# A change to a kernel

A Trainium2 kernel in Tile. Each change is traced through the code before it is run; then its result is given, and at the end why.

## The inputs

From the reference program:

~~~python
D_MODEL = 1024
BATCH = 1
SEQ = 256
DEPTH = 1
N_MEM = 256
CONV_CH = D_MODEL
CONV_WIDTH = 31
N_HEADS = 8
HEAD_DIM = D_MODEL // N_HEADS
ATTN_W = N_HEADS * HEAD_DIM
IDX_HEADS = 8
IDX_DIM = 64
TOPK_MAX = 256
Q_BLOCK = 128
X_HEADS = 4
X_HEAD_DIM = 128
X_W = X_HEADS * X_HEAD_DIM
D_FF = 4 * D_MODEL
EPS = 1e-6
IN_SIZES = (CONV_CH, CONV_CH, ATTN_W, ATTN_W, ATTN_W, IDX_HEADS * IDX_DIM, IDX_DIM, IDX_HEADS, D_MODEL, D_MODEL)
IN_WIDTH = sum(IN_SIZES)
kernel_name = "hybrid_conformer_dsa_gated_block"
_drawn_inputs = setup_inputs
def setup_inputs(seed: int = 0) -> dict:
    key = jax.random.key(seed)
    ks = jax.random.split(key, 24)
    f32 = jnp.float32
    def w(k, shape, fan_in):
        return jax.random.normal(k, shape, f32) * (fan_in ** -0.5)
    def gain(k, shape):
        return 1.0 + 0.02 * jax.random.normal(k, shape, f32)
    def bias(k, shape):
        return 0.02 * jax.random.normal(k, shape, f32)
    return {
        "x": jax.random.normal(ks[0], (BATCH, SEQ, D_MODEL), f32),
        "mem": jax.random.normal(ks[1], (BATCH, N_MEM, D_MODEL), f32),
        "norm_mix_g": gain(ks[2], (DEPTH, D_MODEL)),
        "w_in": w(ks[3], (DEPTH, D_MODEL, IN_WIDTH), D_MODEL),
        "b_gate": bias(ks[4], (DEPTH, 2 * D_MODEL)),
        "conv_w": w(ks[5], (DEPTH, CONV_WIDTH, CONV_CH), CONV_WIDTH),
        "conv_b": bias(ks[6], (DEPTH, CONV_CH)),
        "conv_ln_g": gain(ks[7], (DEPTH, CONV_CH)),
        "conv_ln_b": bias(ks[8], (DEPTH, CONV_CH)),
        "w_conv_out": w(ks[9], (DEPTH, CONV_CH, D_MODEL), CONV_CH),
        "w_attn_out": w(ks[10], (DEPTH, ATTN_W, D_MODEL), ATTN_W),
        "w_mix_out": w(ks[11], (DEPTH, D_MODEL, D_MODEL), D_MODEL),
        "norm_x_g": gain(ks[12], (DEPTH, D_MODEL)),
        "norm_mem_g": gain(ks[13], (DEPTH, D_MODEL)),
        "wx_q": w(ks[14], (DEPTH, D_MODEL, X_W), D_MODEL),
        "wx_kv": w(ks[15], (DEPTH, D_MODEL, 2 * X_W), D_MODEL),
        "wx_o": w(ks[16], (DEPTH, X_W, D_MODEL), X_W),
        "norm_ffn_g": gain(ks[17], (DEPTH, D_MODEL)),
        "w_ff1": w(ks[18], (DEPTH, D_MODEL, D_FF), D_MODEL),
        "w_ff2": w(ks[19], (DEPTH, D_FF, D_MODEL), D_FF),
        "norm_final_g": gain(ks[20], (D_MODEL,)),
    }
def setup_inputs(seed=0):
    import zlib
    import numpy as np
    out = dict(_drawn_inputs(seed))
    spreads = {}
    factors = {'norm_mix_g': 3.263,
     'b_gate': 8.0,
     'conv_b': 3.866,
     'conv_ln_g': 7.228,
     'conv_ln_b': 8.0,
     'norm_x_g': 8.0,
     'norm_mem_g': 8.0,
     'norm_ffn_g': 9.772,
     'norm_final_g': 8.86}
    for name, (base, spread) in spreads.items():
        noise = np.random.default_rng([zlib.crc32(name.encode()), seed]).standard_normal(out[name].shape)
        drawn = base * np.exp(spread * noise) if base else spread * noise
        out[name] = __import__('jax').numpy.asarray(drawn.astype(out[name].dtype))
    for name, factor in factors.items():
        out[name] = (out[name] * factor).astype(out[name].dtype)
    return out
~~~

## The kernel

This version passes the check below.

~~~python
from contextlib import ExitStack
import concourse.bass as bass
import concourse.tile as tile
from concourse import mybir
from concourse.masks import make_identity
from concourse._compat import with_exitstack
F32 = mybir.dt.float32
F32R = mybir.dt.float32r
BF16 = mybir.dt.bfloat16
AF = mybir.ActivationFunctionType
ALU = mybir.AluOpType
AX = mybir.AxisListType
PSUM = bass.MemoryType.PSUM
P = 128
D = 1024
S = 256
KT = D // P
EPS = 1e-6
TAPS = 31
NH = 8
HD = 128
XH = 4
K_TOP = 64
IDX_SCALE = float((8 ** -0.5) * (64 ** -0.5))
ATT_SCALE = float(HD ** -0.5)
NEG_FILL = -1.0e38
NEG_TAKEN = -3.4e38
NEG_BIAS = -1.0e30
STREAM = (
    [("conv", i) for i in range(4)]
    + [("qi", i) for i in range(2)]
    + [("ki", 0)]
    + [("conv", i) for i in range(4, 8)]
    + [("gc", i) for i in range(4)]
    + [("ga", i) for i in range(4)]
    + [("v", i) for i in range(4)]
    + [(n, i) for i in range(4) for n in ("q", "k")]
    + [("xk", i) for i in range(2)]
    + [("ao", i) for i in range(4)]
    + [("xv", i) for i in range(2)]
    + [("co", i) for i in range(4)]
    + [("mix", i) for i in range(4)]
    + [("xq", i) for i in range(2)]
    + [("xo", i) for i in range(2)]
    + [("f1", 0), ("f1", 1)]
    + [(n, i) for i in range(14) for n, i in (("f1", i + 2), ("f2", i))]
    + [("f2", 14), ("f2", 15)]
)
INDEX = {c: n for n, c in enumerate(c for c in STREAM if c[0] != "ki")}
NK = 72
N_CHUNK = KT * S
HALVES = 6
EARLY = (3,)
WHOLE = (("conv", 0), )
class Counted:
    def __init__(self, engine, price):
        self.engine, self.price, self.total = engine, price, 0.0
    def __getattr__(self, name):
        fn = getattr(self.engine, name)
        def call(*args, **kwargs):
            out = kwargs["out"] if "out" in kwargs else args[0]
            n = 1
            for d in out.shape[1:]:
                n *= d
            self.total += self.price(n, args, kwargs)
            return fn(*args, **kwargs)
        return call
def pe_price(n, args, kwargs):
    return n / 2.4 * (1 if args[1].dtype == F32R else 4) + 3
def dve_price(n, args, kwargs):
    pointer = any(isinstance(a, bass.AP) and a.shape[-1] == 1 for a in list(args[2:]) + list(kwargs.values()))
    return n / 0.96 + (125 if pointer else 70)
@with_exitstack
def block_kernel(ctx, tc, x, xt, mem, memt, wst, wki, vecs, convw, out):
    nc = tc.nc
    ctx.enter_context(tc.manual_schedule())
    pe = Counted(nc.tensor, pe_price)
    dve = Counted(nc.vector, dve_price)
    act = nc.scalar.activation
    cst = ctx.enter_context(tc.tile_pool(name="cst", bufs=1))
    big = ctx.enter_context(tc.tile_pool(name="big", bufs=1))
    raws = ctx.enter_context(tc.tile_pool(name="raws", bufs=3))
    highs = ctx.enter_context(tc.tile_pool(name="highs", bufs=HALVES))
    lows = ctx.enter_context(tc.tile_pool(name="lows", bufs=HALVES))
    work = ctx.enter_context(tc.tile_pool(name="work", bufs=2))
    small = ctx.enter_context(tc.tile_pool(name="small", bufs=4))
    psum = ctx.enter_context(tc.tile_pool(name="psum", bufs=2, space=PSUM))
    def t8(name, dt=F32, shape=(P, KT, S)):
        return big.tile(list(shape), dt, tag="t8", bufs=12, name=name)
    def w2(name, dt=F32, shape=(P, 512)):
        return work.tile(list(shape), dt, tag="w2", bufs=8, name=name)
    def bank(tag, bufs, name):
        return psum.tile([P, 512], F32, tag=tag, bufs=bufs, name=name)
    def ps_mm(name):
        return bank("mm", 2, name)
    def ps_acc(name):
        return bank("acc", 4, name)
    def ps_aux(name):
        return bank("aux", 2, name)
    prepared, whole = {}, {}
    nload = [0]
    high_jobs, low_jobs = [], []
    def load(parts=1):
        if nload[0] >= len(STREAM):
            return
        c = nload[0]
        nload[0] += 1
        key = STREAM[c]
        raw = t8(f"raw{c}", F32, (P, N_CHUNK)) if c in EARLY else raws.tile([P, N_CHUNK], F32, tag="raw", name=f"raw{c}")
        n = KT * NK if key[0] == "ki" else N_CHUNK
        src = wki if key[0] == "ki" else wst[INDEX[key]]
        for q in range(parts):
            ns = slice(q * n // parts, (q + 1) * n // parts)
            nc.sync.dma_start(raw[:, ns], src[:, ns])
        if key in WHOLE:
            whole[key] = raw.rearrange("p (k n) -> p k n", k=2 * KT)
            return
        parts = 1 if key[0] == "ki" else 2
        for q in range(parts):
            ns = slice(q * n // parts, (q + 1) * n // parts)
            high_jobs.append(lambda ns=ns, q=q, last=q == parts - 1: high(key, c, raw, ns, q, last))
    def high(key, c, raw, ns, q, last):
        n = ns.stop - ns.start
        hi = highs.tile([P, N_CHUNK // 2], F32R, tag="hi", name=f"hi{c}_{q}")[:, :n]
        lo = lows.tile([P, N_CHUNK // 2], F32R, tag="lo", name=f"lo{c}_{q}")[:, :n]
        act(hi, raw[:, ns], AF.Copy)
        def low():
            dve.tensor_tensor(out=lo, in0=raw[:, ns], in1=hi.bitcast(F32), op=ALU.subtract)
            prepared[(*key, q)] = (hi, lo)
            if last and c not in EARLY:
                load()
        low_jobs.append(low)
    def split_high():
        if high_jobs and nsplit[0] - nused[0] < HALVES - 1:
            nsplit[0] += 1
            high_jobs.pop(0)()
    def split_low():
        if low_jobs:
            low_jobs.pop(0)()
    nsplit, nused = [0], [0]
    def weights(kind, i, half, kt):
        key = (kind, i, half)
        while key not in prepared:
            split_high()
            split_low()
        nused[0] += 1
        return [w.rearrange("p (k n) -> p k n", k=kt) for w in prepared.pop(key)]
    chains, fill, turn, done = [], [], [0], []
    def split_ahead():
        split_low()
        split_high()
    def tick():
        for c in list(chains):
            if next(c, "end") == "end":
                chains.remove(c)
        while (len(fill) > 1 or (fill and (len(done) > 5 or nused[0] < 5))) and dve.total < pe.total:
            fill_one()
        dve.total = max(dve.total, pe.total - 2000)
    def fill_one():
        q = fill[turn[0] % min(2, len(fill))]
        turn[0] += 1
        q.pop(0)()
        if not q:
            fill.remove(q)
    def finish(chain):
        while chain in chains:
            tick()
    def start(gen):
        chains.append(gen)
        return gen
    def split(hi, lo, src):
        act(hi, src, AF.Copy)
        dve.tensor_tensor(out=lo, in0=src, in1=hi.bitcast(F32), op=ALU.subtract)
    def mm3(ps, ah, al, bh, bl, start, stop):
        pe.matmul(ps, ah, bh, start=start, stop=False)
        pe.matmul(ps, ah, bl, start=False, stop=False)
        pe.matmul(ps, al, bh, start=False, stop=stop)
    def tile_b(ps, w, x2, kts=range(KT)):
        ps = ps[: w[0].shape[2]]
        for kt in kts:
            mm3(ps[:, :S], w[0][:, kt, :], w[1][:, kt, :], x2[0][:, kt, :], x2[1][:, kt, :], kt == 0, kt == KT - 1)
    def form_b(kind, i, x2, after):
        for ct in range(2):
            w = weights(kind, i, ct, KT)
            split_ahead()
            ps = ps_mm(f"ps_{kind}{i}{ct}")
            tile_b(ps, w, x2)
            after(2 * i + ct, ps[:, :S])
            tick()
    def form_b_late(kind, i, x2, after, late=1):
        ws, banks = [], []
        for ct in range(2):
            ws.append(weights(kind, i, ct, KT))
            split_ahead()
            banks.append(ps_mm(f"ps_{kind}{i}{ct}")[:, :S])
            tile_b(banks[ct], ws[ct], x2, range(KT - late))
        for ct in range(2):
            tile_b(banks[ct], ws[ct], x2, range(KT - late, KT))
            after(2 * i + ct, banks[ct])
            tick()
    def copy_to(dst):
        return lambda ct, ps: act(dst[:, ct, :], ps, AF.Copy)
    x_rm = t8("x_rm", F32, (P, 2, D))
    for rb in range(2):
        nc.sync.dma_start(x_rm[:, rb, :], x[rb * P : (rb + 1) * P, :])
    vec = cst.tile([P, 80], F32, name="vec")
    nc.gpsimd.dma_start(vec, vecs)
    bgc, bga, cvb, lng, lnb, g_mix, g_mem, g_x, g_ffn, g_out = (vec[:, 8 * j : 8 * j + 8] for j in range(10))
    cw = cst.tile([P, KT, TAPS], F32, name="cw")
    for parts in (2, 2, 1):
        load(parts)
    nc.sync.dma_start(cw, convw.rearrange("p (k t) -> p k t", k=KT))
    for c in EARLY:
        load()
    zero = w2("zero")
    nc.vector.memset(zero, 0.0)
    zero_r = cst.tile([P, 512], F32R, name="zero_r")
    nc.vector.tensor_copy(zero_r, zero)
    ident = cst.tile([P, P], F32, name="ident")
    make_identity(nc, ident)
    half = cst.tile([P, 2], F32, name="half")
    nc.gpsimd.memset(half, -0.5)
    onesd = cst.tile([P, P], F32, name="onesd")
    nc.gpsimd.memset(onesd, 1.0 / D)
    kiz = cst.tile([P, 2, S], F32, name="kiz")
    nc.gpsimd.memset(kiz, 0.0)
    nc.scalar.activation(half, half, AF.Sigmoid, bias=0.0, scale=0.0)
    nc.gpsimd.memset(half, -0.5)
    ps = ps_aux("ps_warm")
    for j in range(10):
        nc.tensor.matmul(ps, zero_r[:, :P], zero_r, start=True, stop=True)
    def power(ms, name):
        rs = small.tile([P, 2], F32, tag="rs", name=f"rs_{name}")
        nc.gpsimd.tensor_tensor(out=rs, in0=ms, in1=half, op=ALU.pow)
        return rs
    def row_square(src, rb, ss):
        junk = w2(f"junk_{src.name if hasattr(src, 'name') else ''}{rb}", BF16, (P, D))
        act(junk, src[:, rb, :], AF.Square, accum_out=ss[:, rb : rb + 1])
    def rsqrt(sums, name):
        ps = ps_aux(f"ps_{name}")
        for rb in range(2):
            pe.matmul(ps[:, 2 * rb : 2 * rb + 2], sums[:, rb * P : rb * P + P], onesd[:, :2], start=True, stop=True)
        ms = small.tile([P, 2], F32, tag="ms", name=f"ms_{name}")
        dve.tensor_scalar(ms, ps[:, :4].rearrange("p (r t) -> p r t", r=2)[:, :, 0], EPS, None, ALU.add)
        return power(ms, name)
    def spread(cols, name):
        ps = ps_aux(f"ps_{name}")
        for rb in range(2):
            pe.transpose(ps[:, rb * P : rb * P + P], cols[:, rb : rb + 1].to_broadcast([P, P]), ident)
        return ps[:, :S]
    def scaled_parts(hi, lo, src, gain):
        act(hi, src, AF.Copy, scale=gain)
        dve.scalar_tensor_tensor(out=lo, in0=src, scalar=gain, in1=hi.bitcast(F32), op0=ALU.mult, op1=ALU.subtract)
    n2 = t8("n_h", F32R), t8("n_l", F32R)
    n_f = t8("n_f")
    ss = small.tile([P, 2], F32, tag="ss", name="ss_n")
    ptn = [ps_acc(f"pt_n{c}") for c in range(4)]
    for rb in range(2):
        row_square(x_rm, rb, ss)
    for rb in range(2):
        ms = small.tile([P, 1], F32, tag="ms1", name=f"ms_n{rb}")
        dve.tensor_scalar(ms, ss[:, rb : rb + 1], 1.0 / D, EPS, ALU.mult, ALU.add)
        rs = small.tile([P, 1], F32, tag="rs1", name=f"rs_n{rb}")
        nc.gpsimd.tensor_tensor(out=rs, in0=ms, in1=half[:, 0:1], op=ALU.pow)
        dve.tensor_scalar(x_rm[:, rb, :], x_rm[:, rb, :], rs[:, 0:1], None, ALU.mult)
        for kt in range(KT):
            pe.transpose(ptn[kt // 2][:, (kt % 2) * S + rb * P : (kt % 2) * S + rb * P + P],
                         x_rm[:, rb, kt * P : kt * P + P], ident)
    for kt in range(KT):
        act(n_f[:, kt, :], ptn[kt // 2][:, (kt % 2) * S : (kt % 2) * S + S], AF.Copy, scale=g_mix[:, kt : kt + 1])
    for c in range(4):
        cs = slice(2 * c, 2 * c + 2)
        split(n2[0][:, cs, :], n2[1][:, cs, :], n_f[:, cs, :])
    split_high()
    split_low()
    split_high()
    pe.total = dve.total = 0.0
    mem2 = t8("mem_h", F32R), t8("mem_l", F32R)
    rs_m = cst.tile([P, 2], F32, name="rs_m")
    mrb = cst.tile([P, S], F32, name="mrb")
    def memory():
        mem_rm = t8("mem_rm", F32, (P, 2, D))
        mem_t = t8("mem_t")
        nc.sync.dma_start(mem_rm, mem.rearrange("(r p) d -> p r d", p=P))
        nc.sync.dma_start(mem_t, memt)
        yield
        yield
        yield
        ss = small.tile([P, 2], F32, tag="ss", name="ss_m")
        for rb in range(2):
            row_square(mem_rm, rb, ss)
            yield
        dve.tensor_scalar(ss, ss, 1.0 / D, EPS, ALU.mult, ALU.add)
        nc.gpsimd.tensor_tensor(out=rs_m, in0=ss, in1=half, op=ALU.pow)
        yield
        act(mrb, spread(rs_m, "mrb"), AF.Copy)
        for kt in range(KT):
            scaled_parts(mem2[0][:, kt, :], mem2[1][:, kt, :], mem_t[:, kt, :], g_mem[:, kt : kt + 1])
            yield
    u = t8("u")
    acc = t8("acc")
    usum = cst.tile([P, S], F32, tag="sums", bufs=2, name="usum")
    def tap(t, s):
        def go():
            j = TAPS - 1 - s
            if s == 0:
                act(acc[:, t, :], u[:, t, :], AF.Identity, scale=cw[:, t, j : j + 1], bias=cvb[:, t : t + 1])
            else:
                dve.scalar_tensor_tensor(out=acc[:, t, s:], in0=u[:, t, : S - s], scalar=cw[:, t, j : j + 1],
                                         in1=acc[:, t, s:], op0=ALU.mult, op1=ALU.add)
            if s == TAPS - 1:
                done.append(t)
                if len(done) == KT:
                    start(layer_norm())
                if len(done) > 1:
                    nc.gpsimd.tensor_tensor(out=usum, in0=usum if len(done) > 2 else acc[:, done[0], :],
                                            in1=acc[:, t, :], op=ALU.add)
        return go
    def conv_tile(i, half):
        key = ("conv", i)
        w = weights("conv", i, half, KT) if key not in WHOLE else None
        split_ahead()
        ps = ps_mm(f"ps_conv{i}{half}")
        if w:
            tile_b(ps, w, n2)
        else:
            for kt in range(KT):
                pe.matmul(ps[:, :S], whole[key][:, half * KT + kt, :], n_f[:, kt, :], start=kt == 0, stop=kt == KT - 1)
        return ps
    def conv_in(i):
        psg = conv_tile(i, 0)
        sg = w2(f"sg{i}", F32, (P, S))
        act(sg, psg[:, :S], AF.Sigmoid)
        tick()
        psa = conv_tile(i, 1)
        dve.tensor_tensor(out=u[:, i, :], in0=psa[:, :S], in1=sg, op=ALU.mult)
        tick()
        tap(i, 0)()
        fill.append([tap(i, s) for s in range(1, TAPS)])
        if ("conv", i) in WHOLE:
            load()
    for i in range(4):
        conv_in(i)
        if i == 1:
            start(memory())
    qi_t = t8("qi_t", F32, (P, 4, S))
    for i in range(2):
        form_b("qi", i, n2, copy_to(qi_t))
    wk = weights("ki", 0, 0, KT)
    split_ahead()
    ps = ps_mm("ps_ki")
    tile_b(ps, wk, n2)
    for j in range(2):
        act(kiz[j * 64 : j * 64 + 64, j, :], ps[:64, :S], AF.Copy)
    wi_t = w2("wi_t", F32, (P, S))
    act(wi_t[64:NK, :], ps[64:NK, :S], AF.Copy, scale=IDX_SCALE)
    tick()
    wi = cst.tile([P, 2, 8], F32, name="wi")
    bias = [cst.tile([P, P * (qb + 1)], F32, name=f"bias{qb}") for qb in range(2)]
    def causal(t, qb, value):
        tail = t[:, qb * P :]
        nc.gpsimd.affine_select(out=tail, in_=tail, pattern=[[-1, P]], compare_op=ALU.is_ge, fill=value,
                                base=0, channel_multiplier=1)
    def choose(qb, score):
        def turn(r):
            def go():
                m8 = small.tile([P, 8], F32, tag="m8", name=f"m8_{qb}_{r}")
                dve.max(out=m8, in_=score)
                dve.match_replace(out=score, in_to_replace=m8, in_values=score, imm_value=NEG_TAKEN)
            return go
        def mask():
            dve.tensor_scalar(bias[qb], score, -3.3e38, NEG_BIAS, ALU.is_gt, ALU.mult)
            causal(bias[qb], qb, NEG_BIAS)
        return [turn(r) for r in range(K_TOP // 8)] + [mask]
    def index_scores():
        ps = ps_aux("ps_wi")
        for rb in range(2):
            pe.transpose(ps[:, rb * 8 : rb * 8 + 8], wi_t[64:NK, rb * P : rb * P + P], ident[64:NK, 64:NK])
        dve.tensor_copy(wi, ps[:, :16].rearrange("p (r h) -> p r h", r=2))
        for qb in range(2):
            nk = P * (qb + 1)
            score = cst.tile([P, nk], F32, name=f"score{qb}")
            for hp in range(4):
                ps = ps_acc(f"ps_idx{qb}{hp}").rearrange("p (j n) -> p j n", j=2)
                pe.matmul(ps[:, :, :nk], qi_t[:, hp, qb * P : qb * P + P], kiz[:, :, :nk], start=True, stop=True)
                rl = w2(f"rl{qb}{hp}", F32, (P, 2, S))
                act(rl[:, :, :nk], ps[:, :, :nk], AF.Relu)
                yield
                for j in range(2):
                    h = 2 * hp + j
                    if h == 0:
                        dve.tensor_scalar(score, rl[:, j, :nk], wi[:, qb, 0:1], None, ALU.mult)
                    else:
                        dve.scalar_tensor_tensor(out=score, in0=rl[:, j, :nk], scalar=wi[:, qb, h : h + 1], in1=score,
                                                 op0=ALU.mult, op1=ALU.add)
            causal(score, qb, NEG_FILL)
            yield
            fill.insert(0, choose(qb, score))
    start(index_scores())
    for i in range(4, 8):
        conv_in(i)
    gc_t, ga_t = t8("gc_t"), t8("ga_t")
    for kind, dst, b in (("gc", gc_t, bgc), ("ga", ga_t, bga)):
        for i in range(4):
            form_b(kind, i, n2,
                   lambda ct, ps: act(dst[:, ct, :], ps, AF.Sigmoid, bias=b[:, ct : ct + 1]))
    def form_a(kind, hf, x2, dst, scale):
        accs = [ps_acc(f"ps_{kind}{hf}{rb}") for rb in range(2)]
        for q in range(4):
            wh, wl = weights(kind, 2 * hf + q // 2, q % 2, 2)
            split_ahead()
            for rb in range(2):
                rows = slice(rb * P, rb * P + P)
                for k in range(2):
                    kt = 2 * q + k
                    mm3(accs[rb], x2[0][:, kt, rows], x2[1][:, kt, rows], wh[:, k, :], wl[:, k, :],
                        kt == 0, kt == KT - 1)
                if q == 3:
                    act(dst[:, rb, hf * 512 : hf * 512 + 512], accs[rb], AF.Copy, scale=scale[rb])
            tick()
    v_rm = t8("v_rm", F32, (P, 2, D))
    for hf in range(2):
        form_a("v", hf, n2, v_rm, (1.0, 1.0))
    u2 = []
    table = small.tile([P, 1], F32, tag="table", name="table")
    nc.gpsimd.memset(table, 0.0)
    def layer_norm():
        u2.extend((t8("u_h", F32R), t8("u_l", F32R)))
        yield
        yield
        mub = ps_acc("ps_mub")[:, :S]
        pe.matmul(mub, onesd, usum, start=True, stop=True)
        mub_s = w2("mub_s", F32, (P, S))
        act(mub_s, mub, AF.Copy)
        yield
        mub = mub_s.unsqueeze(1).to_broadcast([P, 2, S])
        vs = w2("vs", F32, (P, 2, S))
        pairs = [slice(2 * c, 2 * c + 2) for c in range(4)]
        for c, cs in enumerate(pairs):
            dve.tensor_tensor(out=acc[:, cs, :], in0=acc[:, cs, :], in1=mub, op=ALU.subtract)
            sq = vs if c == 0 else w2(f"sq_vr{c}", F32, (P, 2, S))
            act(sq, acc[:, cs, :], AF.Square)
            if c > 1:
                dve.tensor_tensor(out=vs, in0=vs, in1=before, op=ALU.add)
            before = sq
            if c % 2:
                yield
        dve.tensor_tensor(out=vs, in0=vs, in1=before, op=ALU.add)
        dve.tensor_tensor(out=vs[:, 0, :], in0=vs[:, 0, :], in1=vs[:, 1, :], op=ALU.add)
        yield
        yield
        rs = rsqrt(vs[:, 0, :], "vr")
        yield
        while len(headed) < NH:
            yield
        act(table, table, AF.Silu)
        rsb = w2("rsb", F32, (P, S))
        act(rsb, spread(rs, "rsb"), AF.Copy)
        yield
        rsb = rsb.unsqueeze(1).to_broadcast([P, 2, S])
        for c, cs in enumerate(pairs):
            dve.tensor_tensor(out=acc[:, cs, :], in0=acc[:, cs, :], in1=rsb, op=ALU.mult)
            for t in (2 * c, 2 * c + 1):
                act(acc[:, t, :], acc[:, t, :], AF.Silu, scale=lng[:, t : t + 1], bias=lnb[:, t : t + 1])
            if c > 0:
                parts_of(pairs[c - 1])
            if c % 2:
                yield
        parts_of(pairs[3])
    def parts_of(cs):
        dve.tensor_copy(u2[0][:, cs, :], acc[:, cs, :])
        dve.tensor_tensor(out=u2[1][:, cs, :], in0=acc[:, cs, :], in1=u2[0][:, cs, :].bitcast(F32), op=ALU.subtract)
    o2 = t8("o_h", F32R), t8("o_l", F32R)
    parts = (slice(0, P), slice(P, 3 * P))
    def head(h, q, k):
        yield
        ps = ps_aux(f"ps_s{h}")
        pe.matmul(ps[:, 0:P], q[:, 0:P], k[:, 0:P], start=True, stop=True)
        pe.matmul(ps[:, P : 3 * P], q[:, P:S], k, start=True, stop=True)
        t = w2(f"att_t{h}", F32, (P, 3 * P))
        mx = small.tile([P, 2], F32, tag="mx", name=f"mx{h}")
        sm = small.tile([P, 2], F32, tag="sm", name=f"sm{h}")
        for qb in range(2):
            dve.tensor_tensor_reduce(out=t[:, parts[qb]], in0=ps[:, parts[qb]], in1=bias[qb], scale=1.0,
                                     scalar=-3.0e38, op0=ALU.add, op1=ALU.max, accum_out=mx[:, qb : qb + 1])
        dve.tensor_scalar(mx, mx, -ATT_SCALE, None, ALU.mult)
        yield
        p = w2(f"att_p{h}", F32, (P, 3 * P))
        for qb in range(2):
            act(p[:, parts[qb]], t[:, parts[qb]], AF.Exp, bias=mx[:, qb : qb + 1], scale=ATT_SCALE,
                accum_out=sm[:, qb : qb + 1])
        yield
        dve.reciprocal(sm, sm)
        yield
        for qb in range(2):
            act(p[:, parts[qb]], p[:, parts[qb]], AF.Copy, scale=sm[:, qb : qb + 1])
        yield
        pt = ps_aux(f"ps_pt{h}")
        for j in range(3):
            pe.transpose(pt[:, j * P : j * P + P], p[:, j * P : j * P + P], ident)
        ptr = w2(f"ptr{h}", F32, (P, 3 * P))
        act(ptr, pt[:, : 3 * P], AF.Copy)
        yield
        po = ps_acc(f"ps_o{h}")
        hs = slice(h * HD, h * HD + HD)
        pe.matmul(po[:, 0:P], v_rm[:, 0, hs], ptr[:, 0:P], start=True, stop=True)
        pe.matmul(po[:, P:S], v_rm[:, 0, hs], ptr[:, P : 2 * P], start=True, stop=False)
        pe.matmul(po[:, P:S], v_rm[:, 1, hs], ptr[:, 2 * P : 3 * P], start=False, stop=True)
        split(o2[0][:, h, :], o2[1][:, h, :], po[:, :S])
        headed.append(h)
    heads, headed = [], []
    def qk(name):
        return big.tile([P, 2, S], F32, tag="qk", bufs=4, name=name)
    for i in range(4):
        q, k = qk(f"q{i}"), qk(f"k{i}")
        form_b("q", i, n2, lambda ct, ps: act(q[:, ct % 2, :], ps, AF.Copy))
        def after_k(ct, ps):
            act(k[:, ct % 2, :], ps, AF.Copy)
            heads.append(start(head(ct, q[:, ct % 2, :], k[:, ct % 2, :])))
        form_b("k", i, n2, after_k)
    kv = t8("kv", F32, (P, 2, XH * S))
    kx = kv[:, 0, :].rearrange("p (h n) -> p h n", h=XH)
    vx = kv[:, 1, :].rearrange("p (r n) -> p r n", r=2)
    for i in range(2):
        form_b("xk", i, mem2,
               copy_to(kx))
    for c in heads:
        finish(c)
    ya = t8("ya")
    for i in range(4):
        form_b("ao", i, o2, copy_to(ya))
    form_a("xv", 0, mem2, vx, (rs_m[:, 0:1], rs_m[:, 1:2]))
    while fill:
        fill_one()
    while chains:
        tick()
    h_t = t8("h_t")
    nc.sync.dma_start(h_t, xt)
    m2 = t8("mix_h", F32R), t8("mix_l", F32R)
    low_due = []
    def gated(ct, ps):
        dve.tensor_tensor(out=gc_t[:, ct, :], in0=ps, in1=gc_t[:, ct, :], op=ALU.mult)
        dve.tensor_tensor(out=gc_t[:, ct, :], in0=gc_t[:, ct, :], in1=ga_t[:, ct, :], op=ALU.add)
        act(m2[0][:, ct, :], gc_t[:, ct, :], AF.Copy)
        if low_due:
            low_due.pop()()
        low_due.append(lambda: dve.tensor_tensor(out=m2[1][:, ct, :], in0=gc_t[:, ct, :],
                                                 in1=m2[0][:, ct, :].bitcast(F32), op=ALU.subtract))
        if ct < KT - 1:
            gate_branch(ct + 1)
    def gate_branch(ct):
        dve.tensor_tensor(out=ga_t[:, ct, :], in0=ya[:, ct, :], in1=ga_t[:, ct, :], op=ALU.mult)
    gate_branch(0)
    for i in range(4):
        form_b("co", i, u2, gated)
    low_due.pop()()
    class Squares:
        def __init__(self, name):
            self.name, self.due, self.sums = name, [], w2(f"sums_{name}", F32, (P, 2, S))
        def pair(self, ct):
            src = h_t[:, ct : ct + 2, :]
            if ct == 0:
                act(self.sums, src, AF.Square)
                return
            sq = w2(f"sq_{self.name}{ct}", F32, (P, 2, S))
            act(sq, src, AF.Square)
            if ct < KT - 2:
                self.due.append(lambda: dve.tensor_tensor(out=self.sums, in0=self.sums, in1=sq, op=ALU.add))
            else:
                self.last = sq
        def add(self):
            if self.due:
                self.due.pop()()
        def rsqrt(self, ps):
            self.add()
            for src, first in ((self.sums, True), (self.last, False)):
                for rb in range(2):
                    for j in range(2):
                        pe.matmul(ps[rb], src[:, j, rb * P : rb * P + P], onesd[:, :2], start=first and j == 0,
                                  stop=not first and j == 1)
            ms = small.tile([P, 2], F32, tag="ms", name=f"ms_{self.name}")
            for rb in range(2):
                dve.tensor_scalar(ms[:, rb : rb + 1], ps[rb][:, 0:1], EPS, None, ALU.add)
            return power(ms, self.name)
    def residual(x2, g):
        def go(ct, ps):
            if ct == 3:
                dve.tensor_tensor(out=kx, in0=kx, in1=mrb.unsqueeze(1).to_broadcast([P, XH, S]), op=ALU.mult)
            dve.tensor_tensor(out=h_t[:, ct, :], in0=ps, in1=h_t[:, ct, :], op=ALU.add)
            scaled_parts(x2[0][:, ct, :], x2[1][:, ct, :], h_t[:, ct, :], g[:, ct : ct + 1])
            if ct % 2 == 1:
                sq_x.pair(ct - 1)
            else:
                sq_x.add()
        return go
    sq_x = Squares("cx")
    c2 = t8("cx_h", F32R), t8("cx_l", F32R)
    for i in range(4):
        (form_b_late if i == 0 else form_b)("mix", i, m2, residual(c2, g_x))
    sc = small.tile([P, 2], F32, tag="sc", name="sc")
    nsc = small.tile([P, 2], F32, tag="nsc", name="nsc")
    ox2 = t8("ox_h", F32R, (P, XH, S)), t8("ox_l", F32R, (P, XH, S))
    qx = t8("qx", F32, (P, XH, S))
    def cross_scale():
        rs = sq_x.rsqrt([ps_acc(f"ps_cx{rb}")[:, :2] for rb in range(2)])
        yield
        dve.tensor_scalar(sc, rs, ATT_SCALE, None, ALU.mult)
        dve.tensor_scalar(nsc, rs, -ATT_SCALE, None, ALU.mult)
    def cross_head(h):
        yield
        ps = ps_acc(f"ps_xs{h}").rearrange("p (r n) -> p r n", r=2)
        for rb in range(2):
            pe.matmul(ps[:, rb, :], qx[:, h, rb * P : rb * P + P], kx[:, h, :], start=True, stop=True)
        mx = small.tile([P, 2], F32, tag="mx", name=f"xmx{h}")
        dve.tensor_reduce(out=mx, in_=ps, axis=AX.X, op=ALU.max)
        dve.tensor_tensor(out=mx, in0=mx, in1=nsc, op=ALU.mult)
        sm = small.tile([P, 2], F32, tag="sm", name=f"xsm{h}")
        p = w2(f"xp{h}", F32, (P, 2, S))
        for rb in range(2):
            act(p[:, rb, :], ps[:, rb, :], AF.Exp, bias=mx[:, rb : rb + 1], scale=sc[:, rb : rb + 1],
                accum_out=sm[:, rb : rb + 1])
        yield
        dve.reciprocal(sm, sm)
        for rb in range(2):
            dve.tensor_scalar(p[:, rb, :], p[:, rb, :], sm[:, rb : rb + 1], None, ALU.mult)
        yield
        pt = ps_aux(f"ps_xpt{h}").rearrange("p (k n) -> p k n", k=2)
        for rb in range(2):
            for kb in range(2):
                pe.transpose(pt[:, kb, rb * P : rb * P + P], p[:, rb, kb * P : kb * P + P], ident)
        ptr = w2(f"xptr{h}", F32, (P, 2, S))
        act(ptr, pt, AF.Copy)
        yield
        po = ps_aux(f"ps_xo{h}")
        for kb in range(2):
            pe.matmul(po[:, :S], vx[:, kb, h * HD : h * HD + HD], ptr[:, kb, :], start=kb == 0, stop=kb == 1)
        split(ox2[0][:, h, :], ox2[1][:, h, :], po[:, :S])
    heads = []
    def after_xq(ct, ps):
        act(qx[:, ct, :], ps, AF.Copy)
        heads.append(start(cross_head(ct)))
    start(cross_scale())
    for i in range(2):
        (form_b_late if i == 0 else form_b)("xq", i, c2, after_xq)
    tick()
    tick()
    banks_of = {}
    def open_banks(name):
        banks = [ps_acc(f"ps_{name}{c}") for c in range(4)]
        for b in banks:
            pe.matmul(b, zero_r[:, :P], zero_r, start=True, stop=False)
        banks_of.update({ct: banks[ct // 2].rearrange("p (j n) -> p j n", j=2) for ct in range(KT)})
        return [banks[ct // 2][:, (ct % 2) * S : (ct % 2) * S + S] for ct in range(KT)]
    def form_c(kind, i, dst, x2, ks):
        for k in range(2):
            w = weights(kind, i, k, 1)
            split_ahead()
            for ct in range(KT):
                cs = slice(ct * P, ct * P + P)
                mm3(dst[ct], w[0][:, 0, cs], w[1][:, 0, cs], x2[0][:, ks + k, :], x2[1][:, ks + k, :], False, False)
            tick()
    def form_c_last(kind, i, dst, x2, ks, after):
        w = [weights(kind, i, k, 1) for k in range(2)]
        for ct in range(KT):
            if ct % 4 == 0:
                split_ahead()
            cs = slice(ct * P, ct * P + P)
            for k in range(2):
                mm3(dst[ct], w[k][0][:, 0, cs], w[k][1][:, 0, cs], x2[0][:, ks + k, :], x2[1][:, ks + k, :],
                    False, k == 1 and ct % 2 == 1)
            if ct % 2 == 1:
                after(ct - 1)
            if ct % 4 == 3:
                tick()
    f2 = t8("ff_h", F32R), t8("ff_l", F32R)
    dst = open_banks("xo")
    form_c("xo", 0, dst, ox2, 0)
    finish(heads[3])
    lows_of = []
    sq_f = Squares("ff")
    def xo_residual(ct):
        cs = slice(ct, ct + 2)
        dve.tensor_tensor(out=h_t[:, cs, :], in0=banks_of[ct], in1=h_t[:, cs, :], op=ALU.add)
        for t in (ct, ct + 1):
            act(f2[0][:, t, :], h_t[:, t, :], AF.Copy, scale=g_ffn[:, t : t + 1])
        sq_f.pair(ct)
        if lows_of:
            lows_of.pop()()
        def low():
            for t in (ct, ct + 1):
                dve.scalar_tensor_tensor(out=f2[1][:, t, :], in0=h_t[:, t, :], scalar=g_ffn[:, t : t + 1],
                                         in1=f2[0][:, t, :].bitcast(F32), op0=ALU.mult, op1=ALU.subtract)
            sq_f.add()
        lows_of.append(low)
    form_c_last("xo", 1, dst, ox2, 2, xo_residual)
    lows_of.pop()()
    r2b = cst.tile([P, S], F32, name="r2b")
    def ff_scale():
        rs = sq_f.rsqrt([ps_aux(f"ps_ff{rb}")[:, :2] for rb in range(2)])
        yield
        r2 = small.tile([P, 2], F32, tag="r2", name="r2")
        dve.tensor_tensor(out=r2, in0=rs, in1=rs, op=ALU.mult)
        act(r2b, spread(r2, "r2b"), AF.Copy)
        scaled.append(True)
    scaled = []
    start(ff_scale())
    def activation(ps, ct, sh, sl):
        t = w2(f"ft{ct}", F32, (P, S))
        act(t, ps, AF.Relu)
        yield
        while not scaled:
            yield
        t2 = w2(f"ft2{ct}", F32, (P, S))
        dve.tensor_tensor(out=t2, in0=t, in1=r2b, op=ALU.mult)
        dve.tensor_tensor(out=t, in0=t2, in1=t, op=ALU.mult)
        split(sh, sl, t)
    def ff1(c):
        parts = t8(f"fs{c}", F32R, (P, 4, S))
        jobs = []
        form_b("f1", c, f2, lambda ct, ps: jobs.append(
            start(activation(ps, ct, parts[:, ct % 2, :], parts[:, 2 + ct % 2, :]))))
        return parts[:, :2, :], parts[:, 2:, :], jobs
    pending = [ff1(0), ff1(1)]
    dst = open_banks("ff")
    sq_o = Squares("fin")
    hg = t8("hg")
    def scale_out(ct):
        for t in (ct, ct + 1):
            act(hg[:, t, :], h_t[:, t, :], AF.Copy, scale=g_out[:, t : t + 1])
    def last_residual(ct):
        cs = slice(ct, ct + 2)
        dve.tensor_tensor(out=h_t[:, cs, :], in0=banks_of[ct], in1=h_t[:, cs, :], op=ALU.add)
        sq_o.pair(ct)
        if ct > 0:
            scale_out(ct - 2)
        if ct > 2:
            sq_o.add()
    for c in range(16):
        if c < 14:
            pending.append(ff1(c + 2))
        sh, sl, jobs = pending.pop(0)
        for job in jobs:
            finish(job)
        if c < 15:
            form_c("f2", c, dst, (sh, sl), 0)
        else:
            form_c_last("f2", c, dst, (sh, sl), 0, last_residual)
    scale_out(6)
    rb = spread(sq_o.rsqrt([ps_aux(f"ps_fin{rb}")[:, :2] for rb in range(2)]), "finb")
    rb_s = w2("rb_s", F32, (P, S))
    act(rb_s, rb, AF.Copy)
    for c in (3, 0, 1, 2):
        cs = slice(2 * c, 2 * c + 2)
        eng, by = (nc.gpsimd, rb_s) if c == 3 else (dve, rb)
        eng.tensor_tensor(out=hg[:, cs, :], in0=hg[:, cs, :], in1=by.unsqueeze(1).to_broadcast([P, 2, S]),
                          op=ALU.mult)
    for c in (0, 1, 3, 2):
        cs = slice(2 * c, 2 * c + 2)
        nc.sync.dma_start(out[:, cs, :], hg[:, cs, :])
def _stream(np, w):
    w_in = w["w_in"]
    a, g, q, k, v, qi = (w_in[:, o : o + n] for o, n in
                         ((0, D), (D, D), (2 * D, D), (3 * D, D), (4 * D, D), (5 * D, 512)))
    gc, ga = w_in[:, 5704 : 5704 + D], w_in[:, 6728 : 6728 + D]
    def cols(m, i):
        return m[:, i * 256 : i * 256 + 256].reshape(KT, P, 2, P).transpose(2, 0, 1, 3).reshape(2 * KT, P, P)
    def quarter(m, i, nkt):
        hf, kq = divmod(i, nkt // 4)
        return m[kq * 512 : kq * 512 + 512, hf * 512 : hf * 512 + 512].reshape(4, P, 512)
    out = np.empty((len(INDEX), P, KT * S), np.float32)
    for (kind, i), n in INDEX.items():
        if kind == "conv":
            c = cols(np.concatenate([g[:, i * P : i * P + P], a[:, i * P : i * P + P]], 1), 0)
        elif kind == "v":
            c = quarter(v, i, 8)
        elif kind == "xv":
            c = quarter(w["wx_kv"][:, 512:], i, 8)
        elif kind == "xo":
            c = w["wx_o"][i * 256 : i * 256 + 256].reshape(2, P, D)
        elif kind == "f2":
            c = w["w_ff2"][i * 256 : i * 256 + 256].reshape(2, P, D)
        else:
            m = {"qi": qi, "q": q, "k": k, "gc": gc, "ga": ga, "ao": w["w_attn_out"], "co": w["w_conv_out"], "mix": w["w_mix_out"],
                 "xk": w["wx_kv"][:, :512], "xq": w["wx_q"], "f1": w["w_ff1"]}[kind]
            c = cols(m, i)
        out[n] = c.transpose(1, 0, 2).reshape(P, KT * S)
    ki, wi = w_in[:, 5632:5696], w_in[:, 5696:5704]
    ki = np.concatenate([ki, wi], 1).reshape(KT, P, NK).transpose(1, 0, 2).reshape(P, KT * NK)
    return out, np.ascontiguousarray(ki)
def kernel(**inputs):
    import numpy as np
    import concourse.bacc as bacc
    from concourse.bass_utils import run_bass_kernel_spmd
    w = {n: np.asarray(a) for n, a in inputs.items()}
    w = {n: (a[0] if n != "norm_final_g" else a) for n, a in w.items()}
    wst, wki = _stream(np, w)
    def cols(v):
        return v.reshape(-1, P).T
    def feature_major(m):
        return np.ascontiguousarray(m.reshape(S, KT, P).transpose(2, 1, 0))
    vecs = np.ascontiguousarray(np.concatenate([cols(w[n]) for n in (
        "b_gate", "conv_b", "conv_ln_g", "conv_ln_b", "norm_mix_g", "norm_mem_g", "norm_x_g", "norm_ffn_g",
        "norm_final_g")], 1))
    convw = np.ascontiguousarray(w["conv_w"].reshape(TAPS, KT, P).transpose(2, 1, 0).reshape(P, KT * TAPS))
    arrays = {"x": np.ascontiguousarray(w["x"]), "xt": feature_major(w["x"]),
              "mem": np.ascontiguousarray(w["mem"]), "memt": feature_major(w["mem"]), "wst": wst, "wki": wki,
              "vecs": vecs, "convw": convw}
    nc = bacc.Bacc("TRN2", target_bir_lowering=False, num_devices=1)
    args = [nc.dram_tensor(f"in_{n}_dram", a.shape, mybir.dt.from_np(a.dtype), kind="ExternalInput").ap()
            for n, a in arrays.items()]
    args.append(nc.dram_tensor("out_0_dram", (P, KT, S), F32, kind="ExternalOutput").ap())
    with tile.TileContext(nc) as tc:
        block_kernel(tc, *args)
    r = run_bass_kernel_spmd(nc, [{f"in_{n}_dram": a for n, a in arrays.items()}], core_ids=[0])
    out = np.asarray(r.results[0]["out_0_dram"])
    return np.ascontiguousarray(out.transpose(2, 1, 0)).reshape(1, S, D)
~~~

## The check

Each version is built for the chip and then run in the instruction-level simulator with its race detector on. The run must end, and the outputs must be finite and agree with the reference within bounds. A version can fail by a data race, a semaphore race, a deadlock, NaN or inf, wrong values, a read of memory that it has not written, or a refusal by the build. The simulator fills memory that was never written with NaN and refuses most reads of bytes that still belong to an earlier tile. Tile gives a tile its slot at its first write; tiles of one tag take their slots in the order in which the code first writes them, while other ready work may be reordered; a deadlock over slots is found when the kernel is built.

## Change 1, to the kernel above

~~~diff
--- before.py
+++ after.py
@@ -571,13 +571,16 @@
         def add(self):
             if self.due:
                 self.due.pop()()
-        def rsqrt(self, ps):
+        def fold(self, last):
             self.add()
-            for src, first in ((self.sums, True), (self.last, False)):
+            if last:
+                dve.tensor_tensor(out=self.sums, in0=self.sums, in1=self.last, op=ALU.add)
+            dve.tensor_tensor(out=self.sums[:, 0, :], in0=self.sums[:, 0, :], in1=self.sums[:, 1, :], op=ALU.add)
+        def by_row(self, ps, parts):
+            for n, part in enumerate(parts):
                 for rb in range(2):
-                    for j in range(2):
-                        pe.matmul(ps[rb], src[:, j, rb * P : rb * P + P], onesd[:, :2], start=first and j == 0,
-                                  stop=not first and j == 1)
+                    pe.matmul(ps[rb], part[:, rb * P : rb * P + P], onesd[:, :2], start=n == 0,
+                              stop=n == len(parts) - 1)
             ms = small.tile([P, 2], F32, tag="ms", name=f"ms_{self.name}")
             for rb in range(2):
                 dve.tensor_scalar(ms[:, rb : rb + 1], ps[rb][:, 0:1], EPS, None, ALU.add)
@@ -602,7 +605,9 @@
     ox2 = t8("ox_h", F32R, (P, XH, S)), t8("ox_l", F32R, (P, XH, S))
     qx = t8("qx", F32, (P, XH, S))
     def cross_scale():
-        rs = sq_x.rsqrt([ps_acc(f"ps_cx{rb}")[:, :2] for rb in range(2)])
+        sq_x.fold(True)
+        yield
+        rs = sq_x.by_row([ps_acc(f"ps_cx{rb}")[:, :2] for rb in range(2)], [sq_x.sums[:, 0, :]])
         yield
         dve.tensor_scalar(sc, rs, ATT_SCALE, None, ALU.mult)
         dve.tensor_scalar(nsc, rs, -ATT_SCALE, None, ALU.mult)
@@ -683,24 +688,28 @@
         dve.tensor_tensor(out=h_t[:, cs, :], in0=banks_of[ct], in1=h_t[:, cs, :], op=ALU.add)
         for t in (ct, ct + 1):
             act(f2[0][:, t, :], h_t[:, t, :], AF.Copy, scale=g_ffn[:, t : t + 1])
-        sq_f.pair(ct)
         if lows_of:
             lows_of.pop()()
         def low():
             for t in (ct, ct + 1):
                 dve.scalar_tensor_tensor(out=f2[1][:, t, :], in0=h_t[:, t, :], scalar=g_ffn[:, t : t + 1],
                                          in1=f2[0][:, t, :].bitcast(F32), op0=ALU.mult, op1=ALU.subtract)
-            sq_f.add()
         lows_of.append(low)
     form_c_last("xo", 1, dst, ox2, 2, xo_residual)
     lows_of.pop()()
     r2b = cst.tile([P, S], F32, name="r2b")
     def ff_scale():
-        rs = sq_f.rsqrt([ps_aux(f"ps_ff{rb}")[:, :2] for rb in range(2)])
-        yield
-        r2 = small.tile([P, 2], F32, tag="r2", name="r2")
-        dve.tensor_tensor(out=r2, in0=rs, in1=rs, op=ALU.mult)
-        act(r2b, spread(r2, "r2b"), AF.Copy)
+        for ct in range(0, KT, 2):
+            sq_f.pair(ct)
+            if ct == 4:
+                yield
+            sq_f.add()
+        sq_f.fold(True)
+        yield
+        ms = ps_aux("ps_ff_ms")[:, :S]
+        pe.matmul(ms, onesd, sq_f.sums[:, 0, :], start=True, stop=True)
+        dve.tensor_scalar(r2b, ms, EPS, None, ALU.add)
+        dve.reciprocal(r2b, r2b)
         scaled.append(True)
     scaled = []
     start(ff_scale())
@@ -717,7 +726,7 @@
     def ff1(c):
         parts = t8(f"fs{c}", F32R, (P, 4, S))
         jobs = []
-        form_b("f1", c, f2, lambda ct, ps: jobs.append(
+        (form_b if c else form_b_late)("f1", c, f2, lambda ct, ps: jobs.append(
             start(activation(ps, ct, parts[:, ct % 2, :], parts[:, 2 + ct % 2, :]))))
         return parts[:, :2, :], parts[:, 2:, :], jobs
     pending = [ff1(0), ff1(1)]
@@ -746,7 +755,9 @@
         else:
             form_c_last("f2", c, dst, (sh, sl), 0, last_residual)
     scale_out(6)
-    rb = spread(sq_o.rsqrt([ps_aux(f"ps_fin{rb}")[:, :2] for rb in range(2)]), "finb")
+    sq_o.fold(False)
+    parts = (sq_o.sums[:, 0, :], sq_o.last[:, 0, :], sq_o.last[:, 1, :])
+    rb = spread(sq_o.by_row([ps_aux(f"ps_fin{rb}")[:, :2] for rb in range(2)], parts), "finb")
     rb_s = w2("rb_s", F32, (P, S))
     act(rb_s, rb, AF.Copy)
     for c in (3, 0, 1, 2):
~~~

### Trace

**1. The hunks, in order.**
- `Squares`: `rsqrt` is replaced by `fold(last)` (DVE adds within `sums`, w2 tag) and `by_row(ps, parts)` (PE into the given banks, DVE into `ms`, pow on GpSimd).
- `cross_scale`: `sq_x.fold(True)`, a new `yield`, then `by_row` on two `acc` banks; `sc` and `nsc` are written after the second `yield`.
- `xo_residual`: `sq_f.pair(ct)` and `sq_f.add()` are removed.
- `ff_scale`: runs the squares itself, then one `onesd` matmul into an `aux` bank, add EPS and reciprocal into `r2b`.
- `ff1`: chunk 0 uses `form_b_late`.
- End: `fold(False)`, then `by_row` with three parts into two `aux` banks.

**2. `fold` and `by_row` arithmetic.** `sums` is [P, 2, 256]. `fold(True)` adds `last`, then `sums[:, 1]` into `sums[:, 0]`. Each matmul takes `part[:, rb*128 : rb*128+128]` as stationary and `onesd[:, :2]` (1/1024) as moving, so the output is [128, 2], the row mean. With one part, `start=n == 0` and `stop=n == len(parts) - 1` are both true. With three parts the flags are T/F, F/F, F/T in order, and the loop goes over rb inside parts. Two groups are open at once, but `ps[0]` and `ps[1]` come from separate `ps_acc` or `ps_aux` tiles, each a bank of its own, so one group's start does not clear the other's bits. Is every term counted once? Final case: pairs 0, 2 and 4 are in `sums`, `last` is pair 6, and both its halves are passed. Yes. The in-place DVE add over `sums[:, 0, :]` uses identical input and output ranges; Tile orders the dependent operations.

**3. `cross_scale`, generator steps against `cross_head`.** Who writes `nsc` and `sc`, and when are they read? The only writers are the last two lines of `cross_scale`:
`dve.tensor_scalar(sc, rs, ATT_SCALE, None, ALU.mult)` and `dve.tensor_scalar(nsc, rs, -ATT_SCALE, None, ALU.mult)`.
Before the change they lay in the generator's second step; now there are three steps: fold; `by_row`; then `sc` and `nsc`.
The readers in `cross_head` are `dve.tensor_tensor(out=mx, in0=mx, in1=nsc, op=ALU.mult)` and the Exp with `scale=sc[:, rb : rb + 1]`. Both lie after its first `yield`, so in its second step.

Ticks by hand. `start(cross_scale())` only appends the generator. `form_b_late("xq", 0, ...)` calls `weights` and `split_ahead` in its first loop; neither calls `tick`. In its second loop:
- ct=0: `after_xq` copies `qx`, then `heads.append(start(cross_head(0)))`. Tick 1: `cross_scale` step 1 (fold); head 0 step 1 (the bare `yield`).
- ct=1: head 1 is started. Tick 2: `cross_scale` step 2 (`by_row`, then the second `yield`); head 0 step 2: matmuls, `tensor_reduce`, then the multiply by `nsc`, and the two Exp with `sc`.
- Next tick, in `form_b("xq", 1)`: `cross_scale` step 3 writes `sc` and `nsc`.

So head 0's read of `nsc` is traced one tick ahead of the write.

**4. Does something close this?** Could an extra tick fall between `start(cross_scale())` and head 0's start? `weights` loops only over `split_high` and `split_low`; those emit `high` and `low`, and `load`, none of which ticks. `tick` loops `for c in list(chains)` with one `next` per chain, so `cross_scale` gets no two steps in a tick. Could the generator have been advanced earlier? `start` appends and returns. Could `sc` and `nsc` have been written earlier under these names? They are created by `small.tile([P, 2], F32, tag="sc", name="sc")` and its twin just above, with tags of their own and no memset. No line closes it.

Could Tile's dependency tracking put the read after the later write? The dependencies follow traced order: a read before any write has no producer, and the later write would become a write after a read. Besides, `manual_schedule` is entered and both are DVE instructions. For head 0 the `nsc` tile has no written bytes at all, and not even a slot, since a slot comes with the first write. Heads 1 to 3 reach their second step at tick 3 or later, after `cross_scale` in the chain order, so they read good values. Only head 0 is hit, on every schedule.

**5. `ff_scale`.** Trips: ct=0 writes `sums` and `add` finds nothing due; ct=2 makes a square and adds it; ct=4 makes a square, yields, then adds it; ct=6 sets `last`. `fold(True)`, yield, then the matmul with `onesd` as stationary: every output partition gets the mean over features for token n, so `r2b` is [128, 256] of mean + EPS, reciprocal, equal to the former rs². The matmul output `ms` has 256 columns in one bank. `dve.tensor_scalar(r2b, ms, ...)` has one PSUM input and an SBUF output, which is legal. `h_t` is not changed until `last_residual`, so the delayed squares read the right version. `scaled.append(True)` comes in step 3, and `activation` yields until then: job 0 holds `ft0` and job 1 `ft1` meanwhile. The w2 tag has 8 slots; `sums`, up to three squares and a few `ft` tiles are live, and the writes that free them do not depend on later slots.

**6. `form_b_late` for f1 chunk 0.** Both `mm` banks are filled up to kt=6, then finished with kt=7. Activation 0's read of bank 0 is emitted by the tick after ct=0, activation 1's in the next tick, before chunk 1 takes the `mm` slots. Two weight halves are held while `split_ahead` may begin a seventh half: six `hi` slots. That ACT copy then waits for the release of the first half, by matmuls which depend on `f2` parts whose ACT and DVE writers precede it. No cycle shows.

**7. End of kernel.** `fold(False)` calls `add()`; `last_residual(6)` has already popped the outstanding square, so that finds nothing due and is harmless. The `aux` tag has two slots; `spread` waits for the first `ps_fin` bank, which its `tensor_scalar` reads before. That closes.

**8. Weighing.** The arithmetic, banks and slots of the other hunks hold. The extra `yield` in `cross_scale` puts the production of `sc` and `nsc` one tick behind cross head 0, whose DVE multiply reads `nsc` never written. It is certain and does not depend on timing. If the read were not refused, the NaN fill would flow into the softmax of head 0, but the read itself comes first. The forecast is a read of memory that was never written.

Verdict before the run: it reads memory that it has not written, or goes out of bounds (chance of passing: 4 in 100).

### Result

The version read memory that it had not written, or went out of bounds.

~~~text
RuntimeError: Attempt to read data for sbuf tensor nsc_3661 (id: 393) accessed memory that's uninitialized
~~~

## Trying a fix

Step 3 found this fault: `nsc_3661` is the `nsc` tile that cross head 0 reads in tick 2, one tick before `cross_scale` writes it. The repair must put both writes in that step; dropping the `yield` after `by_row` does so and keeps the new fold.

~~~diff
--- before.py
+++ after.py
@@ -609,5 +609,4 @@
         yield
         rs = sq_x.by_row([ps_acc(f"ps_cx{rb}")[:, :2] for rb in range(2)], [sq_x.sums[:, 0, :]])
-        yield
         dve.tensor_scalar(sc, rs, ATT_SCALE, None, ALU.mult)
         dve.tensor_scalar(nsc, rs, -ATT_SCALE, None, ALU.mult)
~~~

In tick 2 `cross_scale` stands before head 0 in `chains`, so `by_row`, `sc` and `nsc` are traced before head 0's multiply and Exp. No tile is added; two `ps_cx` banks and one `ps_xs0` bank fit the four `acc` slots. The remaining risk is a hidden fault in the later hunks, such as the eight w2 slots under `ff_scale` or the late f1 chunk, but their order closes when traced. Chance of passing: 93 in 100.

The patched version passed the check.

The run confirms that both scales are written before head 0 reads them, for the check; the patched version was not run on a chip. The patch cures the fault and gives up the tick between `by_row` and the scales. "The repair must put both writes in that step" is too strong: a flag in `cross_head`, like `while not scaled`, would serve too. The later hunks passed only together.

## Why change 1 failed

The deciding rule comes from the code: `tick` gives each chain one step, in the order of `chains`, and a read traced before any write has no producer to wait for. The two-step generator protected the passing kernel: it wrote both scales in its second step, just ahead of head 0's. A chip would be harmed too (not run): head 0 would take its scale and bias from whatever bytes lay there.

The trace in hindsight. The forecast was right. Step 3 decided it with the tick count by hand, and step 4 closed the escapes: `weights` never ticks, and the tile has no other writer. Steps 5 and 6 left the new `ff_scale` order and the seventh weight half as harmless; the patched version passed with those lines unchanged, which settles them for the check. No second fault was named, and none showed.

To carry over. When a `yield` is added to a generator that produces values for other stepped generators, count the ticks to its write and to each consumer's first read, unless a flag makes the consumer wait.
